# A change to a kernel

A Trainium2 kernel in raw Bass. Each change is traced through the code before it is run; then its result is given, and at the end why.

## The inputs

From the reference program:

~~~python
D_MODEL = 1024
BATCH = 1
SEQ = 512
DEPTH = 2
HEAD_DIM = 64
ROPE_THETA = 10000.0
NORM_EPS = 1e-6
D_FF = 4 * D_MODEL
Q_BLOCK = 128
A_HEADS = D_MODEL // (2 * HEAD_DIM)
IDX_HEADS = 4
DSA_TOPK = 256
B_HEADS = D_MODEL // (2 * HEAD_DIM)
B_KV_GROUPS = 2
CMP_BLOCK = 32
CMP_STRIDE = 16
CMP_HIDDEN = 256
SLC_BLOCK = 64
SLC_TOPN = 16
WINDOW = 512
C_HEADS = D_MODEL // (2 * HEAD_DIM)
EVEN_SPLITS = (A_HEADS * HEAD_DIM, HEAD_DIM, HEAD_DIM, IDX_HEADS * HEAD_DIM, HEAD_DIM, IDX_HEADS, B_HEADS * HEAD_DIM, 6 * B_KV_GROUPS * HEAD_DIM, 3 * B_HEADS)
EVEN_IN = sum(EVEN_SPLITS)
EVEN_MIX = (A_HEADS + B_HEADS) * HEAD_DIM
ODD_MIX = C_HEADS * 2 * HEAD_DIM
ODD_IN = 3 * ODD_MIX
DEPTH_2 = 1
GRID_W = 64
N_META = 16
EPS = 1e-6
NA_HEADS = 8
NA_HEAD_DIM = 64
NA_WIDTH = NA_HEADS * NA_HEAD_DIM
NA_WIN_H = 8
NA_WIN_W = 16
HG_HEADS = 4
HG_DK = 128
HG_DV = 128
HG_KDIM = HG_HEADS * HG_DK
HG_VDIM = HG_HEADS * HG_DV
HG_CHUNK = 16
D_FF_2 = 4 * D_MODEL
IN_COLS = sum(IN_SPLIT)
def setup_inputs(seed=0):
    out = dict(first_inputs(seed))
    for name, value in second_inputs(seed + 1).items():
        if name != "x":
            out[name + "_2"] = value
    return out
def setup_inputs(seed=0):
    import zlib
    import numpy as np
    out = dict(_drawn_inputs(seed))
    spreads = {}
    factors = {'even_cmp_pe': 7.324,
     'odd_lambda': 8.0,
     'hg_norm_2': 3.653,
     'na_rpb_2': 8.0,
     'hg_lb_logits_2': 5.391}
    for name, (base, spread) in spreads.items():
        noise = np.random.default_rng([zlib.crc32(name.encode()), seed]).standard_normal(out[name].shape)
        drawn = base * np.exp(spread * noise) if base else spread * noise
        out[name] = jnp.asarray(drawn.astype(out[name].dtype))
    for name, factor in factors.items():
        out[name] = (out[name] * factor).astype(out[name].dtype)
    return out
~~~

## The kernel

This version passes the check below. Parts that the changes do not touch are left out, as marked.

~~~python
import math
from contextlib import ExitStack
import numpy as np
import concourse.bass as bass
from concourse import mybir
F32 = mybir.dt.float32
BF16 = mybir.dt.bfloat16
U8 = mybir.dt.uint8
R32 = mybir.dt.float32r
ALU = mybir.AluOpType
ACT = mybir.ActivationFunctionType
AX = mybir.AxisListType
T = 512
D = 1024
NT = 4
KT = 8
# ... lines 17 to 26 left out
ROW_NAMES = [("mix_norm_g", 16), ("mlp_norm_g", 16), ("norm_mix_2", 8), ("norm_mlp_2", 8),
             ("hg_lb_logits_2", 16), ("even_cmp_pe", 32), ("odd_subln_g", 1), ("hg_norm_2", 4)]
ROW_AT = {}
for _n, _k in ROW_NAMES:
    ROW_AT[_n] = sum(k for _, k in ROW_NAMES[:len(ROW_AT)])
NROWS = sum(k for _, k in ROW_NAMES)
def shape_constants():
# ... lines 34 to 36 left out
    c["c_cos"] = np.tile(np.cos(ang), (4, 1)).astype(np.float32)
    c["c_sin"] = np.tile(np.sin(ang), (4, 1)).astype(np.float32)
    rot = np.zeros((128, 128), np.float32)
    for b in (0, 64):
        for d in range(32):
            rot[b + 32 + d, b + d] = -1.0
            rot[b + d, b + 32 + d] = 1.0
    c["c_rot"] = rot
    c["c_ident"] = np.eye(128, dtype=np.float32)
# ... lines 46 to 67 left out
    def next(self, *names):
        self.n += self.by
        for name in names:
            assert Signal.counting or self.n <= self.values[name], name
            if Signal.counting:
                self.values[name] = self.n
        return self.sem, self.by
    def at(self, name):
        return self.sem, 1 if Signal.counting else self.values[name]
# ... lines 77 to 88 left out
def build(nc, ins, out):
    ctx = ExitStack()
    with ctx:
# ... lines 92 to 98 left out
        banks = ctx.enter_context(nc.psum_tensor("banks", [128, 8, 512], F32))[:, :, :]
        bank = [banks[:, i, :] for i in range(8)]
        h = sb("h", [128, NT, D])
        rows = sb("rows", [NROWS, 128])
        ident = sb("k_c_ident", [128, 128])
# ... lines 104 to 107 left out
        uTh = sb("uTh", [128, KT, T], R32)
        uTl = sb("uTl", [128, KT, T], R32)
        uM = sb("uM", [128, KT, 2 * META], R32)
# ... lines 111 to 114 left out
        ARENA = 17920
# ... lines 116 to 118 left out
        cols = sb("cols", [128, 128])
# ... lines 120 to 130 left out
        cosT = sb("k_c_cos", [128, T])
        sinT = sb("k_c_sin", [128, T])
        rotm = sb("k_c_rot", [128, 128])
# ... lines 134 to 141 left out
        xs = [big[:, ARENA - (i + 1) * D:ARENA - i * D] for i in range(NT)]
# ... lines 143 to 155 left out
        def regions(at, *shapes):
            views = []
            for shape in shapes:
                views.append(region(at, shape))
                at += int(np.prod(shape[1:]))
            return views, at
        def col(name, k):
            return cols[:, ROW_AT[name] + k:ROW_AT[name] + k + 1]
        x_in = [signal(f"x_in{i}", 16) for i in range(NT)]
        ident_in, rows_in, rope_in = signal("ident_in", 16), signal("rows_in", 16), signal("rope_in", 16)
# ... lines 166 to 171 left out
        stored = signal("stored", 16)
        p_mm, p_turn, p_rot = signal("p_mm"), signal("p_turn"), signal("p_rot")
# ... lines 174 to 177 left out
        v_norm, v_up, v_max, v_prob, v_top = [signal(n) for n in ("v_norm", "v_up", "v_max", "v_prob", "v_top")]
        v_misc, v_hg, v_sum, v_go = [signal(n) for n in ("v_misc", "v_hg", "v_sum", "v_go")]
# ... lines 180 to 182 left out
        def wsrc(name, r0, kts, c0, ncols):
            return ins[name][r0:r0 + kts * 128, c0:c0 + ncols].rearrange("(k p) n -> p k n", p=128)
# ... lines 185 to 204 left out
        for g in range(2):
            fm_piece(("in", f"qa{g * 2}"), "even_w_in", g * 256)
            piece(("in", f"qb{g * 2}"), 8, 256, [
                ((lambda v, k=k, s=s: v[:, k, :].rearrange("p (j g d) -> p g j d", g=2, j=2)[:, s]),
                 ins["even_w_in"][k * 128:(k + 1) * 128, 964 + s * 256 + g * 128:964 + s * 256 + (g + 1) * 128]
                 .rearrange("p (j d) -> p j d", j=2)) for s in range(2) for k in range(KT)])
            for c in range(2):
                piece(("w1", c, g), 8, 256, [(whole, ins["even_cmp_w1"][0, c][g * 1024:(g + 1) * 1024, :].rearrange(
                    "(k p) n -> p k n", p=128))], True)
        for c in range(2):
            src = ins["even_w_out"][:, c * 512:(c + 1) * 512]
# ... lines 216 to 222 left out
        for tag, up, down in (("mlp0", "mlp_up_0", "mlp_down_0"), ("mlp1", "mlp_up_1", "mlp_down_1"),
                              ("mlp2", "w_up_2_0", "w_down_2_0")):
            for q in range(4):
                for g in range(4):
                    fm_piece((tag, "up", q, g), up, q * 1024 + g * 256)
                for c in range(2):
                    for g in range(2):
                        rows_q = ins[down][q * 1024:(q + 1) * 1024, c * 512:(c + 1) * 512]
# ... lines 231 to 258 left out
        ORDER, TAKES, SPLITS = [], [], []
# ... lines 260 to 264 left out
        def stage_no(key):
            if to_third(key):
                return 2
            return [k for k in ORDER if not to_third(k)].index(key) % 2
# ... lines 269 to 271 left out
        def halves_of(key):
            kts, ncols, _, _ = SPEC[key]
            b = SPLITS.index(key) % 2
            return WH[b][:, 0:kts * ncols], WL[b][:, 0:kts * ncols]
        def take(pe, key):
            kts, ncols, _, raw = SPEC[key]
            if Signal.counting:
                TAKES.append(key)
                if key[3:4] != ("P",):
                    if key not in ORDER:
                        ORDER.append(key)
                    if key in LOADED_EARLY:
                        ORDER.append(LOADED_EARLY[key])
                elif key[4] == 0:
                    ORDER.extend(key[0:3] + c for c in BLOCKS)
                if not raw:
                    SPLITS.append(key)
# ... lines 289 to 292 left out
            return [x.rearrange("p (k n) -> p k n", n=ncols) for x in halves_of(key)]
        at_split = {}
        def whole_of(key):
            if key[3:4] != ("P",):
                return stage_of(key), piece_in[stage_no(key)].at(key)
            c = SEVEN[key[4]][1]
            if c in ("t1", "t2", "t3", "t4"):
                return (SB if c in ("t2", "t4") else SA), v_sum.at(key[0:3] + (c,))
            return stage_of(key[0:3] + c), piece_in[stage_no(key[0:3] + c)].at(key[0:3] + c)
        def split(e, key, ahead=1):
            last = TAKES.index(key) + ahead
            while at_split[e] <= min(last, len(TAKES) - 1):
                k = TAKES[at_split[e]]
                at_split[e] += 1
                if SPEC[k][3]:
                    continue
                n = SPLITS.index(k)
                hi, lo = halves_of(k)
                source, ready = whole_of(k)
                if e == "act":
                    act = engine[e]
                    act.wait_ge(*ready)
                    if n >= 2:
                        act.wait_ge(*p_mm.at(("free", SPLITS[n - 2])))
                    act.activation(hi, source, ACT.Copy).then_inc(*a_hi.next(k))
                else:
                    dve = engine[e]
                    dve.wait_ge(*a_hi.at(k))
                    dve.tensor_tensor(lo, source, hi.bitcast(F32), ALU.subtract).then_inc(*v_lo.next(k))
        def split_part(e, key, x, parts):
            assert TAKES[at_split[e]] == key
            n = SPLITS.index(key)
            hi, lo = halves_of(key)
            source, ready = whole_of(key)
            s = slice(x * 2048 // parts, (x + 1) * 2048 // parts)
            last = x == parts - 1
            if e == "act":
# ... lines 330 to 336 stand in the diff
                dve.wait_ge(*a_hi.at((key, x)))
                dve.tensor_tensor(lo[:, s], source[:, s], hi[:, s].bitcast(F32), ALU.subtract).then_inc(
                    *v_lo.next((key, x), *([key] if last else [])))
            if last:
                at_split[e] += 1
        engine = {}
        def wait_used(sp, key):
            if SPEC[key][3]:
                sp.wait_ge(*p_mm.at(("free", key)))
            elif is_block(key):
                q = key[0:3]
                if key[3:] == (0, 0):
                    sp.wait_ge(*v_lo.at(q + ("P", 0)))
                    sp.wait_ge(*v_sum.at(q + ("t1",)))
                elif key[3:] == (0, 1):
                    sp.wait_ge(*v_lo.at(q + ("P", 4)))
                    sp.wait_ge(*v_sum.at(q + ("t4",)))
                else:
                    if key[3:] == (1, 1):
                        sp.wait_ge(*v_lo.at(q + ("P", 3)))
                    sp.wait_ge(*v_sum.at(q + ("t3",)))
            else:
                sp.wait_ge(*v_lo.at(key))
        def load_piece(sp, n):
            key = ORDER[n]
            kts, ncols, parts, _ = SPEC[key]
            before = [k for k in ORDER[:n] if stage_no(k) == stage_no(key)]
            if before:
                wait_used(sp, before[-1])
            if key == ("w1", 0, 0):
                sp.wait_ge(*p_turn.at(("n0", KT - 1)))
            elif stage_no(key) == 2 and key[0] != "w1" and key[2] == 0:
                sp.wait_ge(*p_turn.at(({"mlp0": "n1", "mlp1": "n3", "mlp2": "n5"}[key[0]], 1, 7)))
            v = stage_of(key).rearrange("p (k n) -> p k n", n=ncols)
            for dst, src in parts:
                sp.dma_start(dst(v), src).then_inc(*piece_in[stage_no(key)].next(key))
        def products(pe, outp, pairs, start, stop):
            n = len(pairs)
            for k, (lh, ll, rh, rl) in enumerate(pairs):
                for m, (x, y) in enumerate(((lh, rh), (lh, rl), (ll, rh))):
                    t = pe.matmul(outp, x, y, start=(start and k == 0 and m == 0), stop=(stop and k == n - 1 and m == 2))
            return t
        def tokens(k, t0, n):
            if t0 == T:
                return uMh[:, k, 0:n], uMl[:, k, 0:n]
            return uTh[:, k, t0:t0 + n], uTl[:, k, t0:t0 + n]
        def fm(pe, outp, w, c0, tag, n0=0, n=T):
            wh, wl = w
            for k in range(KT):
                if tag is not None:
                    pe.wait_ge(*v_part.at((tag, k)))
                t = products(pe, outp, [(wh[:, k, c0:c0 + 128], wl[:, k, c0:c0 + 128], *tokens(k, n0, n))],
                             k == 0, k == KT - 1)
            return t
        def fm_meta(pe, outp, w, c0, ks=range(KT)):
            wh, wl = w
            for k in ks:
                pe.matmul(outp[:, 0:2 * META], wh[:, k, c0:c0 + 128], uM[:, k, :], start=(k == 0), stop=False)
                t = pe.matmul(outp[:, 0:META], wl[:, k, c0:c0 + 128], uMh[:, k, :], start=False, stop=(k == KT - 1))
            return t
        def tm(pe, outp, w, t0, part, ncols, k0):
            wh, wl = w
# ... lines 399 to 408 stand in the diff
                        t.then_inc(*p_turn.next(("n0", k)))
            yield
        def act_squares(act):
            for i in range(NT):
                act.wait_ge(*x_in[i].at("x"))
                if i >= 2:
                    act.wait_ge(*a_sq.now(1))
                act.activation(Q[i % 2], h[:, i, :], ACT.Square, accum_out=nrm[:, i, 0:1]).then_inc(*a_sq.next(("n0", i)))
            yield
        def act_norm(act):
            act.wait_ge(*v_misc.at("cols"))
            for k in range(KT):
                act.wait_ge(*p_turn.at(("n0", k)))
                act.activation(uTh[:, k, 0:T], bank[k], ACT.Copy, scale=col("mix_norm_g", k)).then_inc(*a_part.next(("n0", k)))
            yield
        def dve_norm(dve):
            for i in range(NT):
# ... lines 426 to 433 stand in the diff
                                         in1=uTh[:, k, 0:T].bitcast(F32), op0=ALU.mult, op1=ALU.subtract).then_inc(
                    *v_part.next(("n0", k)))
            yield
        def pool_norm(pool, tag, twice=False):
            for i in range(NT):
                pool.wait_ge(*v_norm.at((tag, "ms", i)))
                pool.tensor_tensor(nrm[:, i, 5:6], nrm[:, i, 4:5], half[:, 0:1], ALU.pow).then_inc(*g_pow.next((tag, i)))
                if twice:
                    pool.wait_ge(*v_norm.at((tag, "ms2", i)))
                    pool.tensor_tensor(nrm[:, i, 8:9], nrm[:, i, 7:8], half[:, 0:1], ALU.pow).then_inc(
                        *g_pow.next((tag, "2", i)))
            yield
        def pe_add(pe, tag, lhs, nk, ready, free, banks=range(8), cs=range(2)):
            for c in cs:
                for g in range(nk // 4):
                    key = tag + (c, g)
                    wh, wl = take(pe, key)
                    ready(pe, g)
                    for i in range(NT):
                        if g == 0:
                            free(pe, c, i)
                        t = products(pe, bank[banks[c * 4 + i]], [(*lhs(g * 4 + k, i), wh[:, k, :], wl[:, k, :]) for k in range(4)],
                                     g == 0, g == nk // 4 - 1)
                        names = [(tag, c, i)] if g == nk // 4 - 1 else []
                        if i == NT - 1:
                            names.append(("free", key))
                        if names:
                            t.then_inc(*p_mm.next(*names))
                        yield
        def act_add(act, tag, nk):
            for c in range(2):
                for g in range(nk // 4):
                    split("act", tag + (c, g))
                    yield
        def dve_add(dve, tag, nk, banks=range(8)):
            for c in range(2):
                for g in range(nk // 4):
# ... lines 471 to 476 left out
        def pe_add_norm(pe, tag, lhs, ready, free, norm, banks, half=None):
# ... lines 478 to 496 left out
        def pe_turned(pe, norm, i):
            ph, j = divmod(i, 2)
            pe.wait_ge(*v_norm.at((norm, "x", i)))
            if i == 2:
                pe.wait_ge(*v_part.at((norm, 0, KT - 1)))
            for k in (0, 4, 1, 5, 2, 6, 3, 7):
                t = pe.transpose(norm_rows(norm, ph, k)[:, j * 128:(j + 1) * 128], xn[i][:, k * 128:(k + 1) * 128], ident)
                if j and k >= 4:
                    t.then_inc(*p_turn.next((norm, ph, k)))
        def act_parts(act, norm, ph):
            _, gname, g0 = NORMS[norm]
            s = slice(ph * 256, ph * 256 + 256)
            for k in range(KT):
                if k < 4:
                    act.wait_ge(*p_turn.at((norm, ph, k + 4)))
# ... lines 512 to 515 left out
        def dve_parts(dve, norm, ph):
            _, gname, g0 = NORMS[norm]
            s = slice(ph * 256, ph * 256 + 256)
            for k in range(KT):
# ... lines 520 to 552 left out
        def dve_add_norm(dve, tag, norm, banks):
# ... lines 554 to 564 left out
            def mean(i):
                dve.wait_ge(*a_sq.at((tag, 1, i)))
                dve.tensor_tensor(nrm[:, i, 0:1], nrm[:, i, 0:1], nrm[:, i, 1:2], ALU.add).then_inc(*v_norm.next((norm, i)))
                dve.wait_ge(*v_norm.now())
                dve.tensor_scalar(nrm[:, i, 4:5], nrm[:, i, 0:1], 1.0 / D, EPS, ALU.mult, ALU.add).then_inc(
                    *v_norm.next((norm, "ms", i)))
                if gain:
                    dve.wait_ge(*a_sq.at((tag, 1, i, "gain")))
                    dve.tensor_tensor(nrm[:, i, 2:3], nrm[:, i, 2:3], nrm[:, i, 3:4], ALU.add).then_inc(*v_norm.next((norm, "g", i)))
                    dve.wait_ge(*v_norm.now())
                    dve.wait_ge(*g_pow.at((norm, i)))
                    dve.tensor_scalar(nrm[:, i, 6:7], nrm[:, i, 2:3], nrm[:, i, 5:6], nrm[:, i, 5:6], ALU.mult,
                                      ALU.mult).then_inc(*v_norm.next((norm, "sq", i)))
                    dve.wait_ge(*v_norm.now())
                    dve.tensor_scalar(nrm[:, i, 7:8], nrm[:, i, 6:7], 1.0 / D, EPS, ALU.mult, ALU.add).then_inc(
                        *v_norm.next((norm, "ms2", i)))
            def scaled(i):
                dve.wait_ge(*g_pow.at((norm, "2", i) if gain else (norm, i)))
                if gain:
                    dve.tensor_scalar(xn[i], xn[i], nrm[:, i, 5:6], nrm[:, i, 8:9], ALU.mult, ALU.mult).then_inc(
                        *v_norm.next((norm, "x", i)))
                elif norm == "final":
                    dve.scalar_tensor_tensor(out=h[:, i, :], in0=h[:, i, :], scalar=nrm[:, i, 5:6], in1=fgain,
                                             op0=ALU.mult, op1=ALU.mult).then_inc(*v_norm.next((norm, "x", i)))
                else:
                    dve.tensor_scalar(xn[i], h[:, i, :], nrm[:, i, 5:6], None, ALU.mult).then_inc(*v_norm.next((norm, "x", i)))
# ... lines 591 to 595 left out
            if norm == "final":
                dve.wait_ge(*gain_in.at("final"))
# ... lines 598 to 615 left out
            if gain:
                for i in range(NT):
                    dve.scalar_tensor_tensor(out=h[:, i, :], in0=h[:, i, :], scalar=nrm[:, i, 5:6], in1=fgain,
                                             op0=ALU.mult, op1=ALU.mult).then_inc(*v_norm.next((norm, "h", i)))
            yield
        def pe_first(pe, norm, w, banks):
            for ph in range(2):
# ... lines 623 to 625 left out
                for f in range(2):
                    for k in range(KT):
                        pe.wait_ge(*v_part.at((norm, ph, k)))
                        t = products(pe, bank[banks[f]][:, ph * 256:ph * 256 + 256],
                                     [(w[0][:, k, f * 128:(f + 1) * 128], w[1][:, k, f * 128:(f + 1) * 128],
                                       *tokens(k, ph * 256, 256))], k == 0, k == KT - 1)
# ... lines 632 to 883 left out
        def pe_rope(pe, r, hook=None):
            w = None
            for n in range(len(r.units) + 2):
                if n >= 2:
# ... lines 888 to 893 left out
                    else:
                        pe.wait_ge(*rope_in.at("rot"))
                    pe.matmul(bank[3 + m % 2], rotm, r.buf(m), start=True, stop=True).then_inc(*p_rot.next(r.units[m][0]))
# ... lines 897 to 924 left out
        def pool_rope(pool, r):
            for n in range(len(r.units)):
# ... lines 927 to 932 left out
                else:
                    pool.wait_ge(*rope_in.at("rot"))
                pool.tensor_tensor(TT[2 * n % 4][:, 0:T], r.buf(n), cosT, ALU.mult).then_inc(*g_cos.next(name))
                yield
        def dve_rope(dve, r, hook=None):
            for n in range(len(r.units) + 2):
                if n >= 2:
# ... lines 940 to 946 left out
                    else:
                        dve.wait_ge(*rope_in.at("rot"))
                    dve.tensor_tensor(TT[(2 * m + 1) % 4][:, 0:T], bank[3 + m % 2], sinT, ALU.mult).then_inc(
                        *v_rope.next((name, "sin")))
# ... lines 951 to 961 left out
        (qaT, kaT, va, qiT, kiT, qbT, kcT, ksT, vsb, kwT, vcT, vw), at = regions(
            0, [128, 4, T], [128, T], [128, 4, 64], [128, 2, T], [128, T], [128, 4, T], [128, T], [128, T],
            [128, 4, 128], [128, T], [128, T], [128, 4, 128])
# ... lines 965 to 971 left out
        pe_cols = cols[:, ROW_AT["even_cmp_pe"]:ROW_AT["even_cmp_pe"] + 32]
        r_index = Rope("n0", [("ki", ("in", "ki"), 0, kiT, 1.0), ("qi0", ("in", "ki"), 1, qiT[:, 0, :], 1.0),
# ... lines 974 to 1065 left out
        def pe_kc(pe):
# ... lines 1067 to 1071 left out
            pe.matmul(bank[3], rotm, r_kc.buf(0), start=True, stop=True).then_inc(*p_rot.next("kc"))
# ... lines 1073 to 1081 left out
        def dve_kc(dve):
            split("dve", ("in", "kc"))
            dve.wait_ge(*p_rot.at("kc"))
            dve.tensor_tensor(TT[1][:, 0:T], bank[3], sinT, ALU.mult).then_inc(*v_rope.next(("kc", "sin")))
# ... lines 1086 to 1092 left out
        def pool_kc(pool):
            pool.wait_ge(*a_rope.at("kc"))
            pool.wait_ge(*v_rope.at("ka"))
            pool.tensor_tensor(TT[0][:, 0:T], r_kc.buf(0), cosT, ALU.mult).then_inc(*g_cos.next("kc"))
# ... lines 1097 to 1108 left out
        def dve_blocks(dve, c):
            dve.wait_ge(*shifted_in[c].at("X"))
            if c == 0:
                dve.wait_ge(*a_sq.at(("n0", 3)))
# ... lines 1113 to 1123 left out
        def pool_blocks(pool):
            pool.wait_ge(*g_misc.at("lev"))
            pool.dma_start(w2s, ins["even_cmp_w2"].rearrange("o c (f p) d -> p (o c f) d", p=128)).then_inc(*w2_in.next("w2"))
# ... lines 1127 to 1322 left out
        def pe_flip(pe, n):
            b, p = turned(n), PX[n % 4]
            pe.wait_ge(*v_prob.at(("even", n)))
            pe.wait_ge(*(a_flip.at(("even", n - 1)) if n else v_rope.at((ER[0][0], "sin"))))
            for g in range(2):
                for k in range(width(n) // 128):
                    s = slice(k * 128, (k + 1) * 128)
                    t = pe.transpose(b[:, g, s], p[:, g, s], ident)
# ... lines 1331 to 1392 left out
        def pe_er(pe, m, x):
            name, key, part, _ = ER[m]
            if x == 2:
# ... lines 1396 to 1398 left out
                pe.matmul(er_turned(m), rotm, er_buf(m), start=True, stop=True).then_inc(*p_rot.next(name))
                return
            if x == 0:
# ... lines 1402 to 1405 left out
                elif m:
                    pe.wait_ge(*v_rope.at((ER[m - 1][0], "sin")))
# ... lines 1408 to 1420 left out
        def pool_er(pool, m):
# ... lines 1422 to 1424 left out
            pool.tensor_tensor(TT[2 * m % 4][:, 0:T], er_buf(m), cosT, ALU.mult).then_inc(*g_cos.next(name))
        def dve_er(dve, m):
# ... lines 1427 to 1429 left out
            dve.tensor_tensor(TT[(2 * m + 1) % 4][:, 0:T], er_turned(m), sinT, ALU.mult).then_inc(*v_rope.next((name, "sin")))
# ... lines 1431 to 1434 left out
        def split_er(name, n):
            for n0, key in ER_SPLITS.items():
                if n0 <= n < n0 + 4:
                    split_part(name, key, n - n0, 4)
# ... lines 1439 to 1581 left out
        meta_gain = cols[:, ROW_AT["norm_mix_2"]:ROW_AT["norm_mix_2"] + KT].unsqueeze(2).to_broadcast([128, KT, META])
        meta_y = Q[1][:, 0:KT * META].rearrange("p (k n) -> p k n", n=META)
        def pool_meta(pool):
            pool.wait_ge(*a_sq.at((("mlp0", "down", 3), 1, 3)))
            pool.dma_start(Q[0][0:META, :], ins["meta_tokens_2"]).then_inc(*meta_in.next("meta"))
            yield
            pool.wait_ge(*v_norm.at(("meta", "ms")))
# ... lines 1589 to 1596 left out
        def dve_meta(dve):
            dve.wait_ge(*a_sq.at("meta"))
            dve.tensor_scalar(nrm[0:META, 0, 10:11], nrm[0:META, 0, 11:12], 1.0 / D, EPS, ALU.mult, ALU.add).then_inc(
                *v_norm.next(("meta", "ms")))
            dve.wait_ge(*g_pow.at("meta"))
            dve.tensor_scalar(Q[0][0:META, :], Q[0][0:META, :], nrm[0:META, 0, 9:10], None, ALU.mult).then_inc(
                *v_norm.next(("meta", "x")))
            yield
        def pe_meta_columns(pe):
            pe.wait_ge(*v_norm.at(("meta", "x")))
            pe.wait_ge(*values_taken(3))
            for k in range(KT):
                t = pe.transpose(bank[3][:, k * META:(k + 1) * META], Q[0][0:META, k * 128:(k + 1) * 128],
                                 ident[0:META, 0:META])
            t.then_inc(*p_turn.next("meta"))
            yield
        def dve_meta_columns(dve):
            dve.wait_ge(*p_turn.at("meta"))
            dve.tensor_tensor(meta_y, bank[3][:, 0:KT * META].rearrange("p (k n) -> p k n", n=META), meta_gain,
# ... lines 1616 to 1625 left out
        def pool_lambda(pool):
            pool.wait_ge(*p_turn.at(("n2", 1, 7)))
            pool.dma_start(lamb, bass.AP(ins["odd_lambda"].tensor, 0, [[0, 128], [1, 256]])).then_inc(*lambda_in.next("l"))
# ... lines 1629 to 1653 left out
        def pe_dr(pe):
            for m in range(len(DR) + 1):
# ... lines 1656 to 1663 left out
                for hf in range(2):
# ... lines 1665 to 1670 left out
                    if hf == 0 and m:
# ... lines 1672 to 1675 left out
                        else:
                            pe.wait_ge(*v_rope.at((DR[m - 2][0], "sin")))
                        pe.matmul(bank[7], rotm, dr_buf(m - 1), start=True, stop=True).then_inc(*p_rot.next(before))
# ... lines 1679 to 1696 left out
        def pool_dr(pool):
            for m in range(len(DR) + 1):
                if m:
# ... lines 1700 to 1703 left out
                    pool.tensor_tensor(TT[2 * (m - 1) % 4][:, 0:T], dr_buf(m - 1), cosT, ALU.mult).then_inc(*g_cos.next(name))
                yield
                yield
        def dve_dr(dve):
            for m in range(len(DR) + 1):
# ... lines 1709 to 1711 left out
                if m:
# ... lines 1713 to 1716 left out
                    dve.tensor_tensor(TT[(2 * m - 1) % 4][:, 0:T], bank[7], sinT, ALU.mult).then_inc(
                        *v_rope.next((name, "sin")))
# ... lines 1719 to 1777 left out
        def pe_diff_flip(pe, n):
# ... lines 1779 to 1781 left out
            for k in range(i + 1):
                t = pe.transpose(bank[3][:, k * 128:(k + 1) * 128], diff_p(n, 0)[:, k * 128:(k + 1) * 128], ident)
# ... lines 1784 to 1791 left out
        def pe_diff_out(pe, n):
# ... lines 1793 to 1797 left out
            if i == 0 and hh >= 2:
                pe.wait_ge(*v_part.at(("rows", hh - 2)))
# ... lines 1800 to 1812 left out
        def act_rows_square(act, hh):
            act.wait_ge(*p_out.at(("diff", hh * 4 + 3)))
            if hh >= 2:
                act.wait_ge(*v_norm.at(("rows", hh - 2, "ms")))
            elif hh == 1:
                act.wait_ge(*v_part.at("meta"))
            act.activation(Q[hh % 2][:, 0:T], head_bank(hh), ACT.Square).then_inc(*a_sq.next(("rows", hh)))
        def dve_rows_total(dve, hh):
            ss, r = row_norm(hh)
            dve.wait_ge(*a_sq.at(("rows", hh)))
            dve.tensor_reduce(ss, by_rows(Q[hh % 2][:, 0:T]), AX.X, ALU.add).then_inc(*v_norm.next(("rows", hh, "ss")))
            dve.wait_ge(*v_norm.now())
            dve.tensor_scalar(ss, ss, 1.0 / 128, EPS, ALU.mult, ALU.add).then_inc(*v_norm.next(("rows", hh, "ms")))
        def pool_rows_total(pool, hh):
            ss, r = row_norm(hh)
            pool.wait_ge(*v_norm.at(("rows", hh, "ms")))
            pool.tensor_tensor(r, ss, half[:, 0:4], ALU.pow).then_inc(*g_pow.next(("rows", hh)))
        def dve_rows_scale(dve, hh):
            ss, r = row_norm(hh)
            dve.wait_ge(*g_pow.at(("rows", hh)))
            if hh >= 2:
                dve.wait_ge(*p_flip.at(("rows", hh - 2)))
            dve.tensor_tensor(by_rows(OQ[:, hh % 2, :]), by_rows(head_bank(hh)), r.unsqueeze(2).to_broadcast([128, 4, 128]),
                              ALU.mult).then_inc(*v_norm.next(("rows", hh)))
        def pe_rows_turn(pe, hh):
            pe.wait_ge(*v_norm.at(("rows", hh)))
            for i in range(NT):
                s = slice(i * 128, (i + 1) * 128)
                t = pe.transpose(head_bank(hh)[:, s], OQ[:, hh % 2, s], ident)
            t.then_inc(*p_flip.next(("rows", hh)))
        def act_rows_turn(act, hh):
            act.wait_ge(*p_flip.at(("rows", hh)))
            act.wait_ge(*v_misc.at("subg"))
            act.activation(oTh[:, hh, :], head_bank(hh), ACT.Copy, scale=subg).then_inc(*a_part.next(("rows", hh)))
        def dve_rows_rest(dve, hh):
            dve.wait_ge(*a_part.at(("rows", hh)))
            dve.scalar_tensor_tensor(out=oTl[:, hh, :], in0=head_bank(hh), scalar=subg, in1=oTh[:, hh, :].bitcast(F32),
                                     op0=ALU.mult, op1=ALU.subtract).then_inc(*v_part.next(("rows", hh)))
# ... lines 1851 to 1925 left out
        def pe_out1_half(pe):
# ... lines 1927 to 1932 left out
            pe.wait_ge(*v_part.at(("rows", 3)))
            for i in range(NT):
                if i == 0:
                    pe.wait_ge(*a_rope.at("dq7"))
                elif i == 1:
                    pe.wait_ge(*v_rope.at(("dq7", "sin")))
# ... lines 1939 to 1946 left out
            pe.wait_ge(*v_part.at(("rows", 6)))
# ... lines 1948 to 1950 left out
            pe.wait_ge(*v_part.at(("rows", 7)))
# ... lines 1952 to 1957 left out
        def pe_out1(pe):
            def ready(pe, g):
                pe.wait_ge(*v_part.at(("rows", 7)))
            def free(pe, c, i):
                pe.wait_ge(*v_part.at(("rows", 7)))
            return pe_add_norm(pe, ("out1",), out1_rows, ready, free, "n3", BANKS["out1"], pe_out1_half(pe))
        (nq, nk, nv, nbr), at = regions(0, [128, 4, T], [128, 4, T + 2 * META], [128, 4, T], [128, 2, 896])
# ... lines 1965 to 2070 left out
        def pool_pad(pool):
            pool.wait_ge(*p_turn.at(("n4", 1, 7)))
            pool.dma_start(winm, ins["c_win"]).then_inc(*win_in.next("win"))
            pool.dma_start(pad.rearrange("h a b -> (h a) b"), ins["c_zero"]).then_inc(*zero_in.next("zero"))
            pool.wait_ge(*zero_in.at("zero"))
            pool.dma_start(pad[:, :, 48:79], ins["na_rpb_2"].rearrange("o h a b -> (o h) a b")).then_inc(*pad_in.next("pad"))
            pool.wait_ge(*pad_in.at("pad"))
            yield
        def pool_bias(pool, hh):
# ... lines 2080 to 2082 left out
            elif hh == 2:
                pool.wait_ge(*v_norm.at(("n4", 3)))
# ... lines 2085 to 2201 left out
        def pe_na_flip(pe, n):
# ... lines 2203 to 2210 left out
            for g in range(2):
                for k in range(4):
                    s = slice(k * 128, (k + 1) * 128)
                    pe.transpose(bank[3 + g][:, s], q[:, g, s], ident)
            if n + 1 < len(NA):
                pe.wait_ge(*v_max.at(("na", n + 1, "s")))
            for g in range(2):
                t = pe.transpose(NA_META_T[:, g * 128:(g + 1) * 128], q[:, g, T:T + META], ident)
# ... lines 2219 to 2304 left out
        lg = cols[:, ROW_AT["hg_lb_logits_2"]:ROW_AT["hg_lb_logits_2"] + 16].rearrange("p (a l k) -> p a l k", a=2, l=2)
        def gate_part(hd, x, d):
            return region(HG0 + hd % 2 * GSET + GATE_AT[x, d], [128, T if x == "Q" else W])
        def crossed(hd, x, d, m, n, at=0):
# ... lines 2309 to 2370 left out
        for hd in range(4):
            row = slots_of(BESIDE[hd])
            for li in range(7):
# ... lines 2374 to 2376 left out
                if hd and li in (0, 1, 2, 4):
                    SLOTS.append(({0: "keys", 1: "state", 2: "o", 4: "turn"}[li], hd - 1))
                SLOTS += share[1:]
        row = slots_of(BEHIND)
        SLOTS += row[:2] + [("keys", 3)] + row[2:5] + [("state", 3)] + row[5:8] + [("o", 3)] + row[8:14] + [("turn", 3)] + row[14:]
# ... lines 2382 to 2408 left out
        def pe_fill(pe, job, c):
# ... lines 2410 to 2432 left out
            else:
                wh, wl = fill_w[job[0]]
                per = KT // parts_of(job)
# ... lines 2436 to 2496 left out
        def dve_diag(dve, hd):
            dve.wait_ge(*p_hg.at(("diag", hd)))
            dve.tensor_tensor(chunks(AT(hd)), chunks(fill_bank(("diag", hd))), ident.unsqueeze(1).to_broadcast([128, 4, 128]),
# ... lines 2500 to 2580 left out
        def pe_keys(pe, hd):
            for d in range(2):
# ... lines 2583 to 2585 left out
                for c in range(4):
                    t = pe.transpose(b[:, c * 128:(c + 1) * 128], gate_part(hd, "K", d)[:, c * 128:(c + 1) * 128], ident)
                t.then_inc(*p_hg.next((hd, "kh", d)))
            pe_rest_free(pe, hd, "km")
            pe.transpose(rest_bank(hd, "km")[0:META, 0:128], gate_part(hd, "K", 0)[:, T:W], ident).then_inc(*p_hg.next((hd, "km")))
# ... lines 2591 to 2677 left out
        def pe_turn(pe, hd):
            pe_rest_free(pe, hd, "oh")
            pe.wait_ge(*v_hg.at((hd, "oh")))
            for c in range(4):
                t = pe.transpose(rest_bank(hd, "oh")[:, c * 128:(c + 1) * 128], oh[:, c, :], ident)
# ... lines 2683 to 2686 left out
        MIXED = [region(HG0 + 2 * GSET, [128, T]), region(NVM_AT, [128, T]), P[2][:, 0:T], cosT, sinT, selF, Q[1][:, T:2 * T],
# ... lines 2688 to 2716 left out
        def pe_slots(pe):
            for t in range(len(SLOTS)):
# ... lines 2719 to 2723 left out
                else:
                    {"keys": pe_keys, "state": pe_state, "o": pe_o, "turn": pe_turn}[s[0]](pe, s[1])
# ... lines 2726 to 2748 left out
        def dve_slots(dve):
            for t in range(len(SLOTS) + 5):
# ... lines 2751 to 2753 left out
                if s[0] == "turn":
# ... lines 2755 to 2768 left out
                    dve_normed(dve, slot(t - 5)[1])
                if slot(t - 2) == ("level", 0, 0):
                    dve_gain(dve)
                if ended(t - 3)[0] == "y" and ended(t - 3)[1] >= 8:
                    dve_mixed(dve, ended(t - 3)[1])
                if fill_piece(begun(t - 2)):
                    split("dve", fill_piece(begun(t - 2)))
                yield
        def pool_slots(pool):
            for t in range(len(SLOTS) + 5):
                s, job = slot(t), ended(t)
                if s[0] == "level":
                    pool_level(pool, s[1], s[2])
                if ended(t - 1)[0] == "z":
                    pool_gates(pool, *ended(t - 1)[1:])
                if slot(t - 1)[0] == "o":
                    pool_squares(pool, slot(t - 1)[1])
                if slot(t - 4)[0] == "o":
                    pool_pow(pool, slot(t - 4)[1])
                if job[0] == "y" and job[1] >= 8:
                    pool_mix(pool, job[1])
                yield
        def pe_out2(pe):
            def ready(pe, g):
                pe.wait_ge(*v_part.at(("mix", g * 4 + 3)))
            def free(pe, c, i):
                if c == 0 and i < 2:
                    pe.wait_ge(*v_hg.at(("y", 14 + i)))
                elif c == 0:
                    pe.wait_ge(*v_hg.at((3, "at", 6)))
                elif i == 3:
                    pe.wait_ge(*a_hg.at((3, "o")))
                else:
                    pe.wait_ge(*v_hg.at((3, "ohT")))
            return pe_add_norm(pe, ("out2",), uT_rows, ready, free, "n5", BANKS["out2"])
        out_v = out.rearrange("a (i p) d -> (a p) i d", p=128)
        def sp_program(sp):
# ... lines 2806 to 2812 stand in the diff
                "norm_mix_2": ins["norm_mix_2"].rearrange("l (k p) -> (l k) p", p=128),
                "norm_mlp_2": ins["norm_mlp_2"].rearrange("l (k p) -> (l k) p", p=128),
                "hg_lb_logits_2": ins["hg_lb_logits_2"].rearrange("a l (k p) -> (a l k) p", p=128),
                "even_cmp_pe": ins["even_cmp_pe"].rearrange("o c (l2 l) d -> (o c l2) (l d)", l=2),
                "odd_subln_g": ins["odd_subln_g"],
# ... lines 2818 to 2839 stand in the diff
            pe_blocks(pe, 0, 0)
            run(pe_rope(pe, r_query, pe_query_hook))
            pe_er(pe, 0, 0)
            pe_er(pe, 0, 1)
            pe_blocks(pe, 1, 1)
            for x in range(3):
                pe_er(pe, *divmod(2 + x, 3))
            run(pe_compressed(pe), pe_even(pe))
            run(pe_mlp(pe, "mlp0", "n1", "n2"))
            run(pe_values(pe), pe_meta_columns(pe), pe_diff(pe))
            run(pe_mlp(pe, "mlp1", "n3", "n4"))
            run(pe_nq(pe), pe_nk(pe), pe_nv(pe), pe_na(pe))
            run(pe_slots(pe), pe_out2(pe))
# ... lines 2853 to 2860 stand in the diff
            run(act_rope(act, r_query, act_query_hook))
            act_er(act, 0)
            act_blocks(act, 1, 1)
            act_gelu(act)
            act_er(act, 1)
            run(act_even(act), act_add_norm(act, ("out0",), "n1", P[4][:, 0:512]))
            run(act_mlp(act, "mlp0", "n2"))
            run(act_meta(act), act_values(act), act_lambda(act), act_meta_columns(act))
            run(act_diff(act), act_add_norm(act, ("out1",), "n3"))
            run(act_mlp(act, "mlp1", "n4"))
            run(act_nq(act), act_nk(act), act_nv(act), act_bounds(act), act_na(act))
            run(act_slots(act))
            run(act_add_norm(act, ("out2",), "n5"))
            run(act_mlp(act, "mlp2", "final"))
        def dve_program(dve):
# ... lines 2876 to 2884 stand in the diff
            split("dve", ("w1", 0, 0))
            run(dve_gate(dve), dve_rope(dve, r_query, dve_query_hook))
            dve_er(dve, 0)
            split("dve", ("w1", 1, 1))
            dve_gelu(dve)
            run(dve_compressed(dve), dve_even(dve), dve_add_norm(dve, ("out0",), "n1", BANKS["out0"]))
            run(dve_mlp(dve, "mlp0", "n2"))
            run(dve_meta(dve), dve_values(dve), dve_lambda(dve))
            run(dve_meta_columns(dve), dve_meta_rest(dve))
            run(dve_diff(dve), dve_add_norm(dve, ("out1",), "n3", BANKS["out1"]))
            run(dve_mlp(dve, "mlp1", "n4"))
            run(dve_nq(dve), dve_nk(dve), dve_nv(dve), dve_bounds(dve), dve_na(dve))
            run(dve_slots(dve))
            run(dve_add_norm(dve, ("out2",), "n5", BANKS["out2"]))
            run(dve_mlp(dve, "mlp2", "final"))
        def pool_program(pool):
            pool.dma_start(big[:, X0 + 1792:X0 + 1920], ins["c_causal"]).then_inc(*masks_in.next("masks"))
            pool.dma_start(big[:, X0 + 1920:X0 + 2048], ins["c_cmp"]).then_inc(*masks_in.next("masks"))
            pool.wait_ge(*v_misc.at("half"))
            run(pool_norm(pool, "n0"))
            pool.wait_ge(*masks_in.at("masks"))
            pool.wait_ge(*ident_in.at("ident"))
            pool.tensor_copy(causal, big[:, X0 + 1792:X0 + 1920])
            pool.tensor_copy(cmpm, big[:, X0 + 1920:X0 + 2048])
            pool.tensor_copy(identb, ident).then_inc(*g_misc.next("masks"))
            pool.wait_ge(*piece_in[1].at(ORDER[1]))
            pool.dma_start(big[:, X0:X0 + 896], ins["c_lev"]).then_inc(*lev_in.next("lev"))
            pool.wait_ge(*lev_in.at("lev"))
            pool.tensor_copy(lev, big[:, X0:X0 + 896]).then_inc(*g_misc.next("lev"))
            run(pool_rope(pool, r_index), pool_kc(pool), pool_rope(pool, r_keys), pool_blocks(pool))
            run(pool_rope(pool, r_query))
            pool_er(pool, 0)
            run(pool_gelu(pool))
            pool_er(pool, 1)
            run(pool_even(pool))
            run(pool_norm(pool, "n1"), pool_norm(pool, "n2"), pool_lambda(pool))
            run(pool_meta(pool), pool_diff(pool))
            run(pool_norm(pool, "n3"))
            pool.wait_ge(*p_turn.at(("n3", 1, 7)))
            pool.dma_start(fgain, bass.AP(ins["final_norm_g"].tensor, 0, [[0, 128], [1, D]])).then_inc(*gain_in.next("fg"))
# ... lines 2925 to 2930 left out
            pool.wait_ge(*p_turn.at(("n5", 1, 7)))
            pool.dma_start(fgain, bass.AP(ins["norm_final_2"].tensor, 0, [[0, 128], [1, D]])).then_inc(*gain_in.next("final"))
            run(pool_norm(pool, "final"))
# ... lines 2934 to 2940 left out
        def _(sp):
            sp_program(sp)
# ... lines 2943 to 2958 left out
def kernel(**inputs):
# ... lines 2960 to 2964 left out
    ins = {}
    for n, a in arrays.items():
        ins[n] = nc.dram_tensor(n, a.shape, mybir.dt.from_np(a.dtype), kind="ExternalInput").ap()
    for n in ("even_w_in", "even_w_out"):
        ins[n] = ins[n][0]
    for n in ("odd_w_in", "odd_w_out", "w_in_2", "w_na_out_2", "w_hg_out_2", "w_o_2", "w_up_2", "w_down_2"):
        ins[n + "_0"] = ins[n][0]
    for k in range(2):
        ins[f"mlp_up_{k}"] = ins["mlp_w_up"][k]
        ins[f"mlp_down_{k}"] = ins["mlp_w_down"][k]
    out = nc.dram_tensor("out", (1, T, D), F32, kind="ExternalOutput").ap()
    build(nc, ins, out)
    r = run_bass_kernel_spmd(nc, [arrays], core_ids=[0])
    return r.results[0]["out"]
~~~

## The check

Each version is built for the chip and then run in the instruction-level simulator with its race detector on. The run must end, and the outputs must be finite and agree with the reference within bounds. A version can fail by a data race, a semaphore race, a deadlock, NaN or inf, wrong values, a read of memory that it has not written, or a refusal by the build. The simulator fills memory that was never written with NaN and refuses most reads of bytes that still belong to an earlier tile.

## Change 1, to the kernel above

~~~diff
--- before.py
+++ after.py
@@ -330,7 +330,8 @@
                 act = engine[e]
                 if x == 0:
                     act.wait_ge(*ready)
-                    act.wait_ge(*p_mm.at(("free", SPLITS[n - 2])))
+                    if n >= 2:
+                        act.wait_ge(*p_mm.at(("free", SPLITS[n - 2])))
                 act.activation(hi[:, s], source[:, s], ACT.Copy).then_inc(*a_hi.next((key, x), *([key] if last else [])))
             else:
                 dve = engine[e]
@@ -399,10 +400,13 @@
             return products(pe, outp, [(*tokens(k0 + k, t0, part), wh[:, k, 0:ncols], wl[:, k, 0:ncols])
                                        for k in range(4)], k0 == 0, k0 == 4)
         def pe_norm(pe):
+            pe.wait_ge(*ident_in.at("ident"))
+            pe.wait_ge(*rows_in.at("rows"))
+            pe.transpose(bank[7][:, 384:384 + NROWS], rows[:, :], ident[0:NROWS, 0:NROWS]).then_inc(*p_turn.next("cols"))
             for i in range(NT):
                 pe.wait_ge(*v_norm.at(("n0", "x", i)))
-                if i == 0:
-                    pe.wait_ge(*ident_in.at("ident"))
+                if i == NT - 1:
+                    pe.wait_ge(*v_misc.at("cols"))
                 for k in range(KT):
                     t = pe.transpose(bank[k][:, i * 128:(i + 1) * 128], xs[i][:, k * 128:(k + 1) * 128], ident)
                     if i == NT - 1:
@@ -426,8 +430,13 @@
                 dve.wait_ge(*a_sq.at(("n0", i)))
                 dve.tensor_scalar(nrm[:, i, 4:5], nrm[:, i, 0:1], 1.0 / D, EPS, ALU.mult, ALU.add).then_inc(
                     *v_norm.next(("n0", "ms", i)))
+                if i == 1:
+                    dve.wait_ge(*p_turn.at("cols"))
+                    dve.tensor_copy(cols[:, 0:NROWS], bank[7][:, 384:384 + NROWS]).then_inc(*v_misc.next("cols"))
                 dve.wait_ge(*g_pow.at(("n0", i)))
                 dve.tensor_scalar(xs[i], h[:, i, :], nrm[:, i, 5:6], None, ALU.mult).then_inc(*v_norm.next(("n0", "x", i)))
+            for x in range(4):
+                split_part("dve", TAKES[0], x, 4)
             for k in range(KT):
                 dve.wait_ge(*a_part.at(("n0", k)))
                 dve.scalar_tensor_tensor(out=uTl[:, k, 0:T], in0=bank[k], scalar=col("mix_norm_g", k),
@@ -2806,7 +2815,19 @@
             x_v = ins["x"].rearrange("a (i p) d -> (a p) i d", p=128)
             for i in range(NT):
                 sp.dma_start(h[:, i, :], x_v[:, i, :]).then_inc(*x_in[i].next("x"))
-            sp.dma_start(ident, ins["c_ident"]).then_inc(*ident_in.next("ident"))
+            load_piece(sp, 0)
+            load_piece(sp, 1)
+            sp.dma_start(cosT, ins["c_cos"]).then_inc(*rope_in.next("cos"))
+            sp.dma_start(sinT, ins["c_sin"]).then_inc(*rope_in.next("sin"))
+            sp.dma_start(rotm, ins["c_rot"]).then_inc(*rope_in.next("rot"))
+            for n in range(2, len(ORDER)):
+                load_piece(sp, n)
+            for i in range(NT):
+                sp.wait_ge(*v_norm.at(("final", "x", i)))
+                sp.dma_start(out_v[:, i, :], h[:, i, :]).then_inc(*stored.next("out"))
+            sp.wait_ge(*stored.at("out"))
+        def act_rows(act):
+            act.dma_start(ident, ins["c_ident"]).then_inc(*ident_in.next("ident"))
             views = {
                 "mix_norm_g": ins["mix_norm_g"].rearrange("l (k p) -> (l k) p", p=128),
                 "mlp_norm_g": ins["mlp_norm_g"].rearrange("l (k p) -> (l k) p", p=128),
@@ -2818,22 +2839,8 @@
                 "hg_norm_2": ins["hg_norm_2"].rearrange("l (k p) -> (l k) p", p=128),
             }
             for n, k in ROW_NAMES:
-                sp.dma_start(rows[ROW_AT[n]:ROW_AT[n] + k, :], views[n]).then_inc(*rows_in.next("rows"))
-            load_piece(sp, 0)
-            load_piece(sp, 1)
-            sp.dma_start(cosT, ins["c_cos"]).then_inc(*rope_in.next("cos"))
-            sp.dma_start(sinT, ins["c_sin"]).then_inc(*rope_in.next("sin"))
-            sp.dma_start(rotm, ins["c_rot"]).then_inc(*rope_in.next("rot"))
-            for n in range(2, len(ORDER)):
-                load_piece(sp, n)
-            for i in range(NT):
-                sp.wait_ge(*v_norm.at(("final", "x", i)))
-                sp.dma_start(out_v[:, i, :], h[:, i, :]).then_inc(*stored.next("out"))
-            sp.wait_ge(*stored.at("out"))
+                act.dma_start(rows[ROW_AT[n]:ROW_AT[n] + k, :], views[n]).then_inc(*rows_in.next("rows"))
         def pe_program(pe):
-            pe.wait_ge(*rows_in.at("rows"))
-            pe.wait_ge(*ident_in.at("ident"))
-            pe.transpose(bank[7][:, 0:NROWS], rows[:, :], ident[0:NROWS, 0:NROWS]).then_inc(*p_turn.next("cols"))
             run(pe_norm(pe))
             run(pe_rope(pe, r_index))
             run(pe_tokens(pe), pe_index(pe), pe_kc(pe), pe_rope(pe, r_keys))
@@ -2853,8 +2860,10 @@
             run(pe_mlp(pe, "mlp2", "n5", "final"))
         def act_program(act):
             engine["act"], at_split["act"] = act, 0
+            act_rows(act)
             run(act_squares(act))
-            split("act", TAKES[0], 0)
+            for x in range(4):
+                split_part("act", TAKES[0], x, 4)
             run(act_norm(act), act_rope(act, r_index))
             run(act_tokens(act), act_index(act), act_kc(act), act_rope(act, r_keys))
             act_blocks(act, 0, 0)
@@ -2876,9 +2885,6 @@
             engine["dve"], at_split["dve"] = dve, 0
             taking["k"] = dve_topk(dve)
             dve.memset(half, -0.5).then_inc(*v_misc.next("half"))
-            dve.wait_ge(*p_turn.at("cols"))
-            dve.tensor_copy(cols[:, 0:NROWS], bank[7][:, 0:NROWS]).then_inc(*v_misc.next("cols"))
-            split("dve", TAKES[0], 0)
             run(dve_norm(dve), dve_rope(dve, r_index))
             run(dve_tokens(dve), dve_index(dve), dve_kc(dve), dve_rope(dve, r_keys, dve_keys_hook))
             dve_blocks(dve, 1)
~~~

### Trace

**Step 1. The hunks, in order.**
- `split_part`, act side: the `p_mm` "free" wait becomes conditional on `n >= 2`. Touches WH[b] and the p_mm semaphore.
- `pe_norm`: the waits for ident_in and rows_in and the "cols" transpose move here. The target moves from `bank[7][:, 0:NROWS]` to `bank[7][:, 384:384 + NROWS]`. The i == 0 ident wait goes; a wait for v_misc "cols" comes at i == 3.
- `dve_norm`: the copy of bank 7 into `cols` moves to trip i == 1, after "ms" 1 and before the scaling of x1. Four `split_part` calls on TAKES[0] follow the loop.
- `sp_program`: the ident and rows DMAs leave; the pieces, rope tables and output stores are unchanged in order.
- `act_rows`: the ident DMA and eight rows DMAs are issued on the ACT queue.
- `pe_program`: the old waits and transpose are removed.
- `act_program`: `act_rows` is called first, and `split(..., 0)` becomes four parts.
- `dve_program`: the p_turn wait, the copy and the early split are removed.

**Step 2. The guard in `split_part`.** TAKES[0] is the first split key, so n = 0. Without the guard, SPLITS[-2] would be used. With `if n >= 2` the first piece waits only on `ready`, its load. No product has read WH[0] yet, so no earlier reader needs a wait. Later users, through `split_er`, have large n and keep the wait.

**Step 3. Do the four parts cover the piece and name its signals?** `s = slice(x * 2048 // parts, (x + 1) * 2048 // parts)` gives 0:512, 512:1024, 1024:1536, 1536:2048. The first piece serves r_index through ("in", "ki"), with parts 0 and 1 of 128 columns, which fits 8 x 256 = 2048. Its SPEC line is left out. At x = 3 the name list adds `key`, so `a_hi.at(key)` and `v_lo.at(key)` exist for later waits. at_split goes from 0 to 1 on both engines, so the next `split` starts at TAKES[1]. DVE waits `a_hi.at((key, x))` per part, which orders its read of `hi[:, s]`.

**Step 4. Moved loads.** ident_in has one DMA, so 16 means it has landed. rows_in has eight, and `rows_in.at("rows")` takes the last count, 128; a full total is met only when all eight have finished. ACT may issue HWDGE DMAs. Rows are 16+16+8+8+16+32+1+4 = 101, so `rows` is fully written before the transpose. Other readers of ident on Pool keep their ident_in wait. PE now waits for ident before its first transpose, so dropping the i == 0 wait loses nothing.

**Step 5. Bounds and operands of the cols transpose.** 384 + 101 = 485, below 512, so the output stays in one bank. Its input is 101 partitions by 128 and the identity slice is 101 x 101; the output has 128 partitions. The DVE copy is fp32 PSUM to fp32 SBUF. All are legal.

**Step 6. Could there be a cycle?** PE issues the cols transpose before any v_norm wait. DVE trip 0 needs ACT's square and Pool's pow. DVE trip 1 waits p_turn "cols", which needs only the DMAs. PE at i == 3 waits v_misc "cols", already passed by DVE in trip 1. ACT issues its DMAs without waiting. Its split waits for piece 0, which SP loads without a dependency on ACT. No cycle appears.

**Step 7. Readers of `cols`.** `act_norm` waits `v_misc.at("cols")`. DVE uses `col("mix_norm_g", k)` after `a_part.at(("n0", k))`, whose ACT instruction followed that wait. The same-engine read after write is therefore carried by a semaphore chain. v_misc still increments "half" and then "cols", both on DVE.

**Step 8. Bytes of bank 7.** The cols result sits in columns 384:485. PE's trips write 0:128, 128:256, 256:384 and 384:512 for i = 0 to 3. Only i = 3 overlaps by bytes, and `if i == NT - 1: pe.wait_ge(*v_misc.at("cols"))` orders it after the copy. Byte overlap is closed.

**Step 9. Is the DVE read of bank 7 also ordered against trips 0 to 2?** The Trainium skill's PSUM page says that a TensorE write and a VectorE read in the same bank and quadrant at once collide, disjoint columns included, so the guard must go by bank.

On DVE, trip 0 ends with the scaling that increments ("n0", "x", 0). Trip 1 then waits a_sq 1, computes "ms" 1, waits p_turn "cols" and runs `dve.tensor_copy(cols[:, 0:NROWS], bank[7][:, 384:384 + NROWS])`.

On PE, trip 0 waits only `v_norm.at(("n0", "x", 0))`. It then transposes k = 0 to 7, and k = 7 writes `bank[7][:, 0:128]`.

- PE trip 0 after the copy? Its sole wait is x0, which precedes the copy in DVE order. The v_misc wait does not run at i = 0.
- Copy after PE trip 0? The copy waits p_turn "cols", whose producer stands before trip 0 on PE. a_sq 1 depends on the x load and ACT only. Trip 0 increments nothing, since `if i == NT - 1` guards the p_turn increments.

Neither order is enforced. Both accesses cover all 128 partitions of bank 7, so every quadrant is shared.

**Step 10. Trips 1 and 2.** PE trip 1 waits ("n0", "x", 1), incremented by a DVE instruction after the copy on its in-order queue. Trip 2 follows likewise. Only k = 7 of trip 0 is exposed. Timing makes overlap plausible: once x0 is out, DVE has one tiny `tensor_scalar` before the copy if a_sq 1 is already there, while PE runs seven transposes before touching bank 7.

**Step 11. Did the old order have this gap?** There, DVE copied before trip 0's scaling, so x0 ordered every trip after the copy. The move removed that ordering. Elsewhere `act_parts` waits `p_turn.at((norm, ph, k + 4))` before reading block k, which suggests whole-bank ordering where two blocks share a bank; `norm_rows` is left out, so that is only a hint.

**Step 12. Weighing.** Splits, DMA moves, counts and `cols` readers close. The unordered pair in bank 7, PE trip 0 at k = 7 against the DVE copy in trip 1, remains. The bytes differ, so values would probably survive if the checker looked only at bytes; a check by bank should report it. The forecast is a race in the form of a PSUM bank conflict.

Verdict before the run: it fails with a data race (chance of passing: 20 in 100).

### Result

The version failed with a data race.

~~~text
PsumBankConflict: PSUM bank conflict (core 0): DVE READ(banks) and the earlier PE WRITE(banks) both use PSUM bank 7, partitions 0-31, and nothing orders them: the earlier instruction is PE instruction #9 and engine DVE is only synchronized with PE instructions through #1.
Prior Instruction I-4136 :  PE Matmult out=[dt.float32@banks_set+3584:[[4096, 128], [1, 128]]] in=[dt.float32@k_c_ident_set:[[128, 128], [1, 128]], dt.float32@big_set+17792:[[17920, 128], [1, 128]]] start_tensor_calc=True stop_tensor_calc=True is_transpose=True tile_size=(128, 128) tile_position=(0, 0) 
Current Instruction I-15753 : DVE TensorCopy wait:S[p_turn]>=1 out=[dt.float32@cols_set:[[128, 128], [1, 101]]] in=[dt.float32@banks_set+3968:[[4096, 128], [1, 101]]]  update:S[v_misc]++1
~~~

## Trying a fix

Step 9 found this: PE #9 is trip 0's k = 7 transpose at `banks` offset 3584, the DVE copy reads from 3968, and `p_turn` 1 covers only PE #1. PE needs `v_misc` "cols" before that first bank 7 write; waiting there leaves banks 0 to 6 free.

~~~diff
--- before.py
+++ after.py
@@ -406,7 +406,7 @@
             for i in range(NT):
                 pe.wait_ge(*v_norm.at(("n0", "x", i)))
-                if i == NT - 1:
-                    pe.wait_ge(*v_misc.at("cols"))
                 for k in range(KT):
+                    if i == 0 and k == KT - 1:
+                        pe.wait_ge(*v_misc.at("cols"))
                     t = pe.transpose(bank[k][:, i * 128:(i + 1) * 128], xs[i][:, k * 128:(k + 1) * 128], ident)
                     if i == NT - 1:
~~~

The wait orders the DVE copy before trip 0's bank 7 write, and PE queue order carries it to the later trips. The copy needs only the "cols" transpose, the squares and DVE's own earlier work, whose pow comes from Pool; none needs trip 0's k = 7, so no cycle arises. No semaphore count changes. The remaining risk is a second fault in the split parts or in left-out lines, which looks small. Chance of passing: 90 in 100.

The patched version passed the check.

The run confirms that the wait before `bank[7]` in trip 0 closes the conflict; the patched version was not run on a chip. The patch cures the fault and adds no order beyond need: trips 1 to 3 already followed the copy. It holds trip 0's k = 7, and what follows it on PE, until the copy is done, and it keeps the whole change. Copying before trip 0's scaling would also cure it. No run tested the split or DMA hunks alone.

## Why change 1 failed

The rule that decides the case is the PSUM page's: a TensorE write and a VectorE read of one bank and quadrant need an enforced order, even where their bytes are disjoint. Before the change the copy preceded trip 0's scaling, so x0 carried that order.

A chip would be harmed whenever the two accesses overlap. The PSUM page gives `PSUM_COLLISION` and mostly wrong data for the colliding reader, here the values copied into `cols`.

The trace in hindsight. The forecast was right. Step 9 decided it, by testing the copy against PE trip 0 in both directions, and step 10 narrowed the exposure to k = 7 of that trip. The sum of 101 rows, the end column 485 and the rows total 8 × 16 = 128 hold on recount. Step 3 rested on the left-out SPEC line for the first piece, and step 11's hint on the left-out `norm_rows`. The result settles the doubt in step 12 over whether the checker tests by bank: it does. The unchanged split, DMA and `cols` paths also stand in the patched version, which passed the check.

To carry over. When a PSUM access is moved later past a signal that releases another engine, check each access that signal releases by bank and quadrant, since a guard only on the one with overlapping columns can leave another unordered.
